# A change to a kernel

A Trainium2 kernel in raw Bass. Each change is traced through the code before it is run; then its result is given, and at the end why.

## The inputs

From the reference program:

~~~python
D_MODEL = 1024
BATCH = 1
SEQ = 256
DEPTH = 2
N_META = 16
BLOCK = 128
SSD_HEADS = 8
SSD_HEAD_DIM = 64
SSD_D = SSD_HEADS * SSD_HEAD_DIM
SSD_GROUPS = 2
SSD_STATE = 64
SSD_CONV = 4
SSD_CONV_DIM = SSD_D + 2 * SSD_GROUPS * SSD_STATE
FOX_HEADS = 4
FOX_HEAD_DIM = 64
FOX_D = FOX_HEADS * FOX_HEAD_DIM
MLA_HEADS = 4
MLA_Q_LORA = 256
MLA_KV_LORA = 128
MLA_NOPE = 64
MLA_ROPE = 32
MLA_V = 64
MLA_D = MLA_HEADS * MLA_V
ROPE_THETA = 10000.0
D_MIX = SSD_D + FOX_D + MLA_D
IN_SIZES = [SSD_D, SSD_CONV_DIM, SSD_HEADS,
            FOX_D, FOX_D, FOX_D, FOX_HEADS,
            MLA_Q_LORA, MLA_KV_LORA, MLA_ROPE]
N_IN = sum(IN_SIZES)
IN_SPLITS = [int(s) for s in np.cumsum(IN_SIZES)[:-1]]
D_FF = 2816
ALPHA = (2 * DEPTH) ** 0.25
BETA = (8 * DEPTH) ** -0.25
EPS = 1e-5
POOL_WIDTH = D_MODEL // 4
FOURIER_WIDTH = D_MODEL // 4
ATTN_WIDTH = D_MODEL // 2
POOL_WINDOWS = (2, 4, 8, 16)
N_POOL_GROUPS = len(POOL_WINDOWS)
POOL_GROUP_DIM = POOL_WIDTH // N_POOL_GROUPS
def setup_inputs(seed=0):
    out = dict(first_inputs(seed))
    for name, value in second_inputs(seed + 1).items():
        if name != "x":
            out[name + "_2"] = value
    return out
def setup_inputs(seed=0):
    import zlib
    import numpy as np
    out = dict(_drawn_inputs(seed))
    spreads = {}
    factors = {'conv_b': 3.887,
     'd_skip': 8.0,
     'ssd_norm_g': 5.646,
     'mla_q_norm_g': 8.0,
     'mla_kv_norm_g': 8.0,
     'lam_k1_2': 5.152,
     'lam_k2_2': 8.0}
    for name, (base, spread) in spreads.items():
        noise = np.random.default_rng([zlib.crc32(name.encode()), seed]).standard_normal(out[name].shape)
        drawn = base * np.exp(spread * noise) if base else spread * noise
        out[name] = __import__('jax').numpy.asarray(drawn.astype(out[name].dtype))
    for name, factor in factors.items():
        out[name] = (out[name] * factor).astype(out[name].dtype)
    return out
~~~

## The kernel

This version passes the check below. Parts that the changes do not touch are left out, as marked.

~~~python
from contextlib import ExitStack
import numpy as np
import concourse.bass as bass
from concourse import mybir
F32 = mybir.dt.float32
F32R = mybir.dt.float32r
ALU = mybir.AluOpType
ACT = mybir.ActivationFunctionType
AX_X = mybir.AxisListType.X
P = 128
D = 1024
KD = D // P
# ... lines 13 to 15 left out
T1 = SEQ + N_META
T2 = SEQ
N1 = T1 + 2
X_PITCH = 288
D_FF = 2816
NF = D_FF // P
HALF_F = NF // 2
# ... lines 23 to 27 left out
UP_PAIRS, DOWN_PAIRS = NF, KD
# ... lines 29 to 130 left out
            lo, hi = max(t - w // 2, 0), min(t + w - w // 2, 256)
            band[g, lo:hi, t] += 1.0 / (hi - lo)
            band[g, t, t] -= 1.0
    put("band", band.reshape(4, 2, P, 256).transpose(2, 0, 1, 3).reshape(P, -1))
    t, s = np.arange(1, P + 1), np.arange(HALF)
    ang = 2 * np.pi * ((t[:, None] * s[None, :]) % 256) / 256
    once = np.where(t == P, 0.5, 1.0)[:, None]
    put("cs", np.cos(ang) * once)
    put("ss", np.where(t[:, None] == P, 0.0, np.sin(ang)))
    m = np.arange(64)
    ang = 2 * np.pi * ((m[:, None] * m[None, :]) % 64) / 64
    ortho = 1.0 / np.sqrt(256 * 64)
    put("ccos", np.kron(np.eye(2), np.cos(ang) * ortho))
    put("csin", np.kron(np.eye(2), -np.sin(ang) * ortho))
    q = np.arange(256)
    absd = np.abs(q[:, None] - q[None, :])
    slopes = [2.0 ** (-8.0 * (i + 1) / ATT_HEADS) for i in range(ATT_HEADS)]
    c[:, CC_W:] = np.concatenate([(-sl / ATT_SCALE * absd).reshape(2, P, 256).transpose(1, 0, 2).reshape(P, -1)
                                  for sl in slopes], axis=1)
    return c
class Signal:
    def __init__(self, sem, per_layer, start):
        self.sem, self.per_layer, self.start = sem, per_layer, start
    def at(self, layer, n):
        return layer * self.per_layer + (n + self.start)
def build(nc, hidden0, w_up, w_down, w_in1, w_out1, w_in2, w_out2, prm1, prm2, consts, out):
    with ExitStack() as ctx:
        def sb(name, shape, dt=F32):
            return ctx.enter_context(nc.sbuf_tensor(name, shape, dt))
        def sem(name):
            return ctx.enter_context(nc.semaphore(name))
        def signal(name, per_layer, start=0):
            return Signal(sem(name), per_layer, start)
        raw = sb("raw", [P, 2, 2 * W_WIDE])
        w_hi = sb("w_hi", [P, 2, 2 * W_WIDE], F32R)
        w_lo = sb("w_lo", [P, 2, 2 * W_WIDE], F32R)
        sb("gap0", [P, 16])
        x_hi_all = sb("x_hi", [P, KD * X_PITCH], F32R)
        sb("gap1", [P, 96])
        x_lo_all = sb("x_lo", [P, KD * X_PITCH], F32R)
        sb("gap2", [P, 16])
        rstd = sb("rstd", [P, T1])
        h = sb("h", [P, KD, T1])
        pj = sb("pj", [P, IN1, T1])
        PLAIN_HALF = KD * X_PITCH + 96
        PLAIN_AT, PLAIN_W = 640, PLAIN_HALF + KD * X_PITCH
        assert 2 * T1 <= PLAIN_AT and PLAIN_AT + PLAIN_W <= IN1 * T1
        plain = nc.alloc_sbuf_tensor_at("plain", [P, PLAIN_W], F32R, offset=nc.sbuf_base - (IN1 * T1 - PLAIN_AT) * 4)
        silu = sb("silu", [P, 2, T1])
        prod = sb("prod", [P, 2, T1])
        prm = sb("prm", [P, PRM_W])
        cst = sb("cst", [P, CC_W])
        std = sb("std", [P, 2, T1])
        h_sum = sb("h_sum", [P, T1])
        sq_sum = sb("sq_sum", [P, T1])
        neg_mean = sb("neg_mean", [P, T1])
        kept = sb("kept", [P, 2 * KD])
        small = sb("small", [P, 96])
        hid_hi_all = sb("hid_hi", [P, NF * T1], F32R)
        hid_lo_all = sb("hid_lo", [P, NF * T1], F32R)
# ... lines 191 to 196 stand in the diff
        def take(*shape):
            n = int(np.prod(shape))
            a = scr[:, used[0]:used[0] + n]
            used[0] += n
            assert used[0] <= SCRATCH
            if len(shape) == 2:
                a = a.rearrange("p (a b) -> p a b", a=shape[0])
            if len(shape) == 3:
                a = a.rearrange("p (a b c) -> p a b c", a=shape[0], b=shape[1])
            return a
        def con(name, w=128, rows=slice(0, P)):
            return cst[rows, CC[name]:CC[name] + w]
        def par(table, name, k=0, w=1, rows=slice(0, P)):
            return prm[rows, table[name] + k:table[name] + k + w]
# ... lines 211 to 226 stand in the diff
                       for at, src, w, n in ((CC_FIRST, CC_FIRST, CC["rest"] - CC_FIRST, 8), (CC["after"], CC_W, AL_W, 4))
                       for i in range(n)]
        ident = con("ident")
        H_PIECES = ((0, 2), (2, 4), (4, KD))
        HEAD = KD // 2
        CLOCK_STEPS = 6
        OUT_PARTS = ((0, 1), (1, 3), (3, 5), (5, 7), (7, 8))
        def first_part(buffer, u, k0, k1):
            return buffer[:, 0, u * W_NARROW + k0 * P:u * W_NARROW + k1 * P]
        h_in = [sem("h_in0"), sem("h_in1"), sem("h_in2")]
        head_landed = sem("head_landed")
        head_hi = sem("head_hi")
        head_lo = sem("head_lo")
        gained = sem("gained")
        consts_in = sem("consts_in")
        prm_in = sem("prm_in")
        prm_free = sem("prm_free")
        stored = sem("stored")
        raw_landed = [sem("raw_landed0"), sem("raw_landed1")]
        hi_done = sem("hi_done")
        lo_done = sem("lo_done")
        unit_used = sem("unit_used")
        xh_first = sem("xh_first")
        x_ready = sem("x_ready")
        gate_ready = sem("gate_ready")
        silu_done = sem("silu_done")
        up_free = sem("up_free")
        hid_ready = sem("hid_ready")
        resid_ready = sem("resid_ready")
        mean_ready = sem("mean_ready")
        kept_ready = sem("kept_ready")
        mean_negated = sem("mean_negated")
        pairs_levelled = sem("pairs_levelled")
        first_products = sem("first_products")
        first_casts = sem("first_casts")
        ones_set = sem("ones_set")
        half_landed = sem("half_landed")
        plain_high_done = sem("plain_high_done")
        plain_ready = sem("plain_ready")
        square_mean = sem("square_mean")
        neg_ready = sem("neg_ready")
        prod_ready = sem("prod_ready")
        cast_done = sem("cast_done")
        prm1_free = sem("prm1_free")
        h_summed = sem("h_summed")
        sq_summed = sem("sq_summed")
        ln_sq = sem("ln_sq")
        rms_sq = sem("rms_sq")
        var_ready = sem("var_ready")
        std_ready = sem("std_ready")
        normed = sem("normed")
        out_ready = sem("out_ready")
        h_ready = sem("h_ready")
        h_scaled = sem("h_scaled")
        spread = sem("spread")
        rows_copied = sem("rows_copied")
        xh_ready = sem("xh_ready")
        CREDIT, START = 2, 1
        NH = FOX_HEADS + MLA_HEADS
        PAIRS = NH // 2
# ... lines 287 to 387 left out
        cat_hi2 = hid_hi_all[:, 0:KD * T2].rearrange("p (k t) -> p k t", k=KD)
        cat_lo2 = hid_lo_all[:, 0:KD * T2].rearrange("p (k t) -> p k t", k=KD)
        early = [scr[:, at + KD // 2 * T2 + 512 * i:at + KD // 2 * T2 + 512 * (i + 1)]
                 for at in (0, NF * T1) for i in range(2)]
# ... lines 392 to 398 left out
        used[0] = NF * T1 + KD * T2
# ... lines 400 to 437 left out
        def _(sp):
# ... lines 439 to 448 left out
            def ffn(q, turn0, next_src, next_width):
                section(turn0, UP_T, lambda i: w_up[q * NF + i], W_NARROW, lambda i: w_down[q * KD + i], W_WIDE)
                section(turn0 + UP_T, DOWN_T, lambda i: w_down[q * KD + i], W_WIDE, next_src, next_width)
            def layer(l, turn0, sec, q, w_in, n_in, w_out):
# ... lines 453 to 458 left out
                section(turn0 + sec["out"], OUTB // 4, wout, W_NARROW, lambda i: w_up[(q + 1) * NF + i], W_NARROW)
                ffn(q + 1, turn0 + sec["ffn2"], lambda i: w_up[(q + 2) * NF + i], W_NARROW)
# ... lines 461 to 485 left out
        def _(pe):
# ... lines 487 to 514 left out
            def opening_pair():
# ... lines 516 to 518 left out
                for k in range(HEAD):
                    pe.wait_ge(xh_first, k + 1)
                    for u in range(2):
                        step(w_hi, x_hi, u, k, start=k == 0)
                pe.wait_ge(head_lo, 2)
                for k in range(HEAD):
                    pe.wait_ge(x_ready, k + 1)
                    for u in range(2):
                        step(w_lo, x_hi, u, k)
                        step(w_hi, x_lo, u, k)
                pe.wait_ge(lo_done, 2)
                for k in range(HEAD, KD):
                    pe.wait_ge(x_ready, k + 1)
                    for u in range(2):
                        step(w_lo, x_hi, u, k)
                        step(w_hi, x_lo, u, k)
                        last = step(w_hi, x_hi, u, k, stop=k == KD - 1)
                        if k == KD - 1:
                            last.then_inc(unit_used, 1)
            def up(q, turn0, event, T, before={}, opening=False):
                pe.wait_ge(up_free, q * NF + (CREDIT - 1))
# ... lines 540 to 543 left out
                pe.wait_ge(up_free, q * NF + CREDIT)
                for u in range(2):
                    narrow_unit(turn0, 1, u, ps[:, 2 + u, 0:T], T, before=before if u == 0 else {})
                with pe.Fori(0, (UP_T - 1) // 2) as half:
                    for i in range(4):
                        f, j = half * 4 + (2 + i), i % 2
                        pe.wait_ge(up_free, q * NF + f + (CREDIT - 1))
                        for u in range(2):
                            narrow_unit(turn0 + half * 2 + (1 + i // 2), j, u, ps[:, 2 * j + u, 0:T], T)
            def level_up(q, turn0, norm, T):
# ... lines 554 to 556 left out
                pe.wait_ge(up_free, q * NF + (CREDIT - 1))
                first_pair(turn0, LEVEL_NORM[norm], 0, N, xs,
                           {5: lambda: mean(norm, T), 7: lambda: level_variance(norm, T)}, ready=plain_ready)
                pe.wait_ge(up_free, q * NF + CREDIT)
                for u in range(2):
                    unit(turn0, 1, u)
                with pe.Fori(0, (UP_T - 1) // 2) as half:
                    for i in range(4):
                        f, j = half * 4 + (2 + i), i % 2
                        pe.wait_ge(up_free, q * NF + f + (CREDIT - 1))
                        for u in range(2):
                            unit(turn0 + half * 2 + (1 + i // 2), j, u)
            def crossing_up(q, turn0, event, norm, T):
                N, xs = T + 2, (plain_hi, plain_lo)
                pe.wait_ge(up_free, q * NF + (CREDIT - 1))
                first_pair(turn0, LEVEL_NORM[norm], 0, N, xs,
                           {1: lambda: mean_of_parts(norm, T), 3: lambda: variance_of_parts(norm, T)}, ready=plain_ready)
                pe.wait_ge(up_free, q * NF + CREDIT)
                for u in range(2):
                    narrow_unit(turn0, 1, u, ps[:, 2 + u, 0:N], N, xs)
                pe.wait_ge(up_free, q * NF + (CREDIT + 1))
                first_pair(turn0 + 1, event, 0, T, None, {k + 2: lambda k=k: first_square(k) for k in range(KD - 2)})
                last_squares()
                pe.wait_ge(up_free, q * NF + (CREDIT + 2))
                for u in range(2):
                    narrow_unit(turn0 + 1, 1, u, ps[:, 2 + u, 0:T], T)
                with pe.Fori(2, UP_T) as it:
                    for j in range(2):
                        pe.wait_ge(up_free, q * NF + it * 2 + (j - 1 + CREDIT))
# ... lines 586 to 619 left out
            def down(q, turn0, resid, T):
                ha, hb = hid_of(T)
                def turn(it):
                    for j in range(2):
                        pe.wait_ge(resid_ready, resid * KD + it * 2 + (j - 1 + CREDIT))
                        for u in range(2):
                            if isinstance(it, int) and j == 0:
                                pe.wait_ge(hid_ready, q * NF + (u + 1) * HALF_F)
                            pe.wait_ge(lo_done, turn0 * 4 + it * 4 + (2 * j + u + 1))
                            for c in range(HALF_F):
                                f = u * HALF_F + c
                                col = u * W_WIDE + c * P
                                last = three(ps[:, 4 + j, 0:T], j, slice(col, col + P),
                                             ha[:, f, 0:T], hb[:, f, 0:T], f == 0, f == NF - 1)
# ... lines 634 to 643 left out
            def mixer1(l, turn0, event):
                m0 = first_token(l, FQ[0])
                def block(i):
# ... lines 647 to 649 left out
                    narrow_unit(turn0 + i // 4, (i // 2) % 2, i % 2, ps[:, i % IN_BANKS, 0:N1 - m], N1 - m,
                                (x_hi[:, :, m:N1], x_lo[:, :, m:N1]))
# ... lines 652 to 951 left out
                    pe.wait_ge(v_ready.sem, v_ready.at(l, hh + 1))
                    if hh == 0:
                        pe.wait_ge(x_ready, (event + 1) * KD + 2)
                    if hh == 2:
                        pe.wait_ge(nm2_ready.sem, nm2_ready.at(l, 4 * ATT_HEADS))
                    if hh == 3:
                        pe.wait_ge(att_cat.sem, att_cat.at(l, 2))
                    dst = ps[:, O2_BANK[hh], 256 * (hh % 2):256 * (hh % 2) + T2]
                    for k in range(2):
                        last = mm(dst, vtok[:, k, P * hh:P * hh + P], attn_t[:, hh % 2, k, :], start=k == 0, stop=k == 1)
                    last.then_inc(o2_ready.sem, 1)
                def mean_squares(pair):
                    pe.wait_ge(proj2_ready.sem, proj2_ready.at(l, (14, 16)[pair]))
                    for hh in (2 * pair, 2 * pair + 1):
                        pe.wait_ge(o2_sq.sem, o2_sq.at(l, hh + 1))
                        last = mm(ps[:, SS2_BANK[pair], 256 * (hh % 2):256 * (hh % 2) + T2], con("ones128"), sqo[:, hh, :],
                                  start=True, stop=True)
                    last.then_inc(o2_ss.sem, 1)
                first_pair(turn0, event, 0, T2)
                rms_mean_square(norm)
                block(2)
                block(3)
                block(4)
                feature_sums()
                block(5)
                att_s(0)
                block(6)
                token_sums()
                block(7)
                att_s(1)
                block(8)
                block(9)
                att_t(0)
                att_s(2)
                block(10)
                fourier_out()
                block(11)
                att_s(3)
                v_transposes(0)
                block(12)
                att_t(1)
                att_o(0)
                v_transposes(1)
                block(13)
                att_o(1)
                v_transposes(2)
                block(14)
                att_t(2)
                v_transposes(3)
                mean_squares(0)
                block(15)
                att_o(2)
                att_t(3)
                def last_output():
                    att_o(3)
                def last_means():
                    mean_squares(1)
                    window_means()
                return {1: a_transposes, 2: last_output, 3: last_means, 4: pool_out}
            pe.nop().then_inc(unit_used, START)
            pe.wait_ge(ones_set, 1)
            for n in range(CLOCK_STEPS):
                mm(ps[:, 7, 0:T2], rstd[:, 0:P], rstd[:, 0:T2], start=True, stop=True)
            for l in range(DEPTH):
                t0, q, r0 = l * TURNS1, l * 2, l * 3
                T = OUT_T[l]
                if l == 0:
                    up(q, t0 + SEC1["ffn1"], 0, T1, opening=True)
                else:
                    level_up(q, t0 + SEC1["ffn1"], r0 - 1, T1)
                pe.wait_ge(consts_in, 16)
                down(q, t0 + SEC1["ffn1"] + UP_T, r0, T1)
                pe.wait_ge(prm_in, l * 16 + 16)
                last_heads = mixer1(l, t0 + SEC1["in"], l * 2 + 1)
                out_proj(t0 + SEC1["out"], l * 2 + 2, r0 + 1, T, (x_hi, x_lo), OUT1_BANK, last_heads)
                level_up(q + 1, t0 + SEC1["ffn2"], r0 + 1, T)
# ... lines 1028 to 1033 stand in the diff
                    up(q, t0 + SEC2["ffn1"], e0, T2, {1: lambda: rms_mean_square(l * 3)})
# ... lines 1035 to 1041 stand in the diff
            last_mean_square()
        @block.scalar
        def _(act):
            fn = nc.scalar.activation
            def hi_unit(j, u, width):
                c = slice(u * width, (u + 1) * width)
                fn(w_hi[:, j, c], raw[:, j, c], ACT.Copy).then_inc(hi_done, 1)
            def split_hi(turn, j, width, wait_slot=True):
                act.wait_ge(raw_landed[j], turn * 16 + 16)
                if wait_slot:
                    act.wait_ge(unit_used, turn * 4 + (2 * j - 2 + START))
                for u in range(2):
                    hi_unit(j, u, width)
            def hi_next(unit):
                j, u = (unit // 2) % 2, unit % 2
                act.wait_ge(raw_landed[j], (unit // 4) * 16 + 16)
                act.wait_ge(unit_used, unit - 3 + START)
                hi_unit(j, u, W_NARROW)
            def second_pair(turn, u):
                act.wait_ge(raw_landed[1], turn * 16 + 16)
                act.wait_ge(unit_used, turn * 4 + (u - 1 + START))
                hi_unit(1, u, W_NARROW)
            def load_log_exp():
                nc.scalar.add_instruction(mybir.InstLoadActFuncSet(name=nc.get_next_instruction_name(), ins=[], outs=[],
                                                                   act_func_set_id=LOG_EXP_SET))
            def split_next(turn, j, width):
                split_hi(turn + j, 1 - j, width)
            def first_cast(it, j, T):
                act.wait_ge(first_products, it * 2 + j + 1)
                f = slice(it * 2 + j, it * 2 + j + 1)
                src = pj[:, j:j + 1, 0:T] if it == 0 else prod[:, j:j + 1, 0:T]
                fn(hid_of(T)[0][:, f, 0:T], src, ACT.Copy).then_inc(first_casts, 1)
            def up(q, turn0, T, crossing=False):
                def turn(it, next_width):
                    first = isinstance(it, int) and it == 0
                    second = crossing and isinstance(it, int) and it == 1
                    if first:
                        split_next(turn0, 1, W_NARROW)
                    for j in range(2):
                        if not (first or second):
                            split_next(turn0 + it, j, W_NARROW if j == 0 else next_width)
                        act.wait_ge(gate_ready, q * NF + it * 2 + (j + 1))
                        fn(silu[:, j, 0:T], silu[:, j, 0:T], ACT.Silu).then_inc(silu_done, 1)
                    if second:
                        for j in range(2):
                            first_cast(it, j, T)
                if crossing:
                    crossing_up(q, turn0, T)
                    turn(1, W_NARROW)
                else:
                    turn(0, W_NARROW)
                with act.Fori(2 if crossing else 1, UP_T - 1) as it:
                    turn(it, W_NARROW)
                turn(UP_T - 1, W_WIDE)
            def high(table, gain, k, T, N):
                fn(x_of(N)[0][:, k, 0:T], h[:, k, T1 - T:T1], ACT.Identity, scale=par(table, gain, k)).then_inc(xh_ready, 1)
            def square(norm, resid, m, T):
                act.wait_ge(resid_ready, resid * KD + (m + 1 + CREDIT))
                if isinstance(m, int):
                    dst, src = pj[:, KD + m, 0:T], h[:, m, T1 - T:T1]
                else:
# ... lines 1103 to 1209 left out
            def level_up(q, turn0, level, T):
# ... lines 1211 to 1214 left out
                def pair(it, j, width):
# ... lines 1216 to 1219 left out
                    act.wait_ge(gate_ready, q * NF + it * 2 + (j + 1))
# ... lines 1221 to 1223 left out
                    act.wait_ge(prod_ready, level * NF + it * 2 + (j + 1))
# ... lines 1225 to 1237 left out
            def before_mixer_down(turn0, norm, T):
                for m in range(KD):
                    last = m == KD - 1
                    split_next(turn0 + m // 2, m % 2, W_NARROW if last else W_WIDE)
                    if last:
                        for n, name in enumerate(("ln1b", "ln1g")):
                            fn(x_hi[:, :, T + n:T + n + 1], par(P1, name, 0, KD).rearrange("p (k a) -> p k a", a=1), ACT.Copy)
# ... lines 1245 to 1260 left out
            def crossing_up(q, turn0, T):
# ... lines 1262 to 1277 left out
                for j in range(2):
                    act.wait_ge(gate_ready, q * NF + (j + 1))
# ... lines 1280 to 1283 left out
            def mixer1(l, turn0):
# ... lines 1285 to 1351 left out
                def o_high(pair):
# ... lines 1353 to 1358 left out
                    fn(x_hi[:, O_SLOT[pair], 0:T], src, ACT.Copy).then_inc(cat_hi.sem, 1)
# ... lines 1360 to 1368 left out
                def residual(*chunks):
                    for k in chunks:
# ... lines 1371 to 1373 left out
                def ssd_high(c):
                    act.wait_ge(ssd_cat.sem, ssd_cat.at(l, c + 1))
                    fn(x_hi[:, SSD_SLOT + c, 0:OUT_T[l]], pj[:, c, T1 - OUT_T[l]:T1], ACT.Copy).then_inc(cat_hi.sem, 1)
# ... lines 1377 to 1518 left out
                def att_high(hh):
                    act.wait_ge(att_cat.sem, att_cat.at(l, hh + 1))
                    fn(cat_hi2[:, 4 + hh, :], pj[:, Q[hh], 0:T2], ACT.Copy).then_inc(cat2_hi.sem, 1)
                weights(4)
                lambda_exp()
                weights(5)
                weights(6)
                weights(7)
                f_tokens()
                weights(8)
                weights(9)
                cosine_sums()
                exps(0)
                weights(10)
                weights(11)
                exps(1)
                weights(12)
                at_copy(0)
                exps(2)
                weights(13)
                fourier_high()
                weights(14)
                v_tokens(0)
                exps(3)
                weights(15)
                at_copy(1)
                v_tokens(1)
                weights(16)
                square_o(0)
                square_o(1)
                v_tokens(2)
                weights(17)
                at_copy(2)
                v_tokens(3)
                rstd_o((0, 1))
                weights(18)
                weights(19)
                at_copy(3)
                square_o(2)
                a_tokens()
                att_high(0)
                att_high(1)
                square_o(3)
                rstd_o((2,))
                rstd_o((3,))
                att_high(2)
                window_means()
                att_high(3)
                pool_high()
            def opening(landed, k0, k1, done, pieces):
                act.wait_ge(landed, 16)
                for u in range(2):
                    fn(first_part(w_hi, u, k0, k1), first_part(raw, u, k0, k1), ACT.Copy).then_inc(done, 1)
                for i in pieces:
                    act.wait_ge(h_in[i], 16)
                    for k in range(*H_PIECES[i]):
                        fn(x_hi[:, k, 0:T1], h[:, k, :], ACT.Copy).then_inc(xh_first, 1)
            opening(head_landed, 0, HEAD, head_hi, (0, 1))
            opening(raw_landed[0], HEAD, KD, hi_done, (2,))
            act.wait_ge(half_landed, 16)
            hi_unit(1, 0, W_NARROW)
            act.wait_ge(raw_landed[1], 16)
            hi_unit(1, 1, W_NARROW)
            for l in range(DEPTH):
                t0, q, r0 = l * TURNS1, l * 2, l * 3
                T = OUT_T[l]
                if l == 0:
                    up(q, t0 + SEC1["ffn1"], T1)
                else:
                    level_up(q, t0 + SEC1["ffn1"], LEVEL_UP[q], T1)
                act.wait_ge(consts_in, 16)
                act.wait_ge(prm_in, l * 16 + 16)
                before_mixer_down(t0 + SEC1["ffn1"] + UP_T, r0, T1)
                level_norm(r0, t0 + SEC1["in"], T1)
                mixer1(l, t0 + SEC1["in"])
                before_level_out_proj(t0 + SEC1["out"], r0 + 1, "ln2g", "ln2b", T)
                level_norm(r0 + 1, t0 + SEC1["ffn2"], T)
                level_up(q + 1, t0 + SEC1["ffn2"], LEVEL_UP[q + 1], T)
                if l < DEPTH - 1:
                    before_level_down(t0 + SEC1["ffn2"] + UP_T, r0 + 2, "ln3g", "ln3b", T)
                    level_norm(r0 + 2, t0 + TURNS1, T)
                else:
                    before_level_down(t0 + SEC1["ffn2"] + UP_T, r0 + 2, "crossg", "crossb", T)
                    crossing_norm(r0 + 2, t0 + TURNS1, T)
# ... lines 1603 to 1619 stand in the diff
                    last_down(t0 + SEC2["ffn2"] + UP_T, r0 + 2, s0 + 2)
                root(n0 + 2, T2, "eps2")
        @block.vector
        def _(dve):
            v = nc.vector
            def split_lo(turn, j, width):
                for u in range(2):
                    lo_unit(turn, j, u, width)
            def lo_unit(turn, j, u, width):
                dve.wait_ge(hi_done, turn * 4 + (2 * j + u + 1))
                c = slice(u * width, (u + 1) * width)
                v.tensor_tensor(w_lo[:, j, c], raw[:, j, c], w_hi[:, j, c].bitcast(F32), ALU.subtract)\
                    .then_inc(lo_done, 1)
            def lo_next(unit):
                lo_unit(unit // 4, (unit // 2) % 2, unit % 2, W_NARROW)
            def split_next(turn, j, width):
                split_lo(turn + j, 1 - j, width)
            def up(q, turn0, T, *last_waits, crossing=False):
                ha, hb = hid_of(T)
                def take(it, j):
                    gate, upb, half = ps[:, 2 * j, :], ps[:, 2 * j + 1, :], prod[:, j, 0:T]
                    dve.wait_ge(unit_used, turn0 * 4 + it * 4 + (2 * j + 1 + START))
                    v.tensor_tensor(silu[:, j, 0:T], gate[:, 0:T], rstd[:, 0:T], ALU.mult).then_inc(gate_ready, 1)
                    dve.wait_ge(unit_used, turn0 * 4 + it * 4 + (2 * j + 2 + START))
                    v.scalar_tensor_tensor(out=half, in0=upb[:, 0:T], scalar=0.5, in1=rstd[:, 0:T],
                                           op0=ALU.mult, op1=ALU.mult).then_inc(up_free, 1)
                def product(it, j):
                    return pj[:, j:j + 1, 0:T] if it == 0 else prod[:, j:j + 1, 0:T]
                def multiply(it, j):
                    dve.drain()
                    dve.wait_ge(silu_done, q * NF + it * 2 + (j + 1))
                    v.tensor_tensor(product(it, j), prod[:, j:j + 1, 0:T], silu[:, j:j + 1, 0:T], ALU.mult)\
                        .then_inc(first_products, 1)
                def low_product(it, j):
                    f = slice(it * 2 + j, it * 2 + j + 1)
                    dve.wait_ge(first_casts, it * 2 + j + 1)
                    v.tensor_tensor(hb[:, f, 0:T], product(it, j), ha[:, f, 0:T].bitcast(F32), ALU.subtract)\
                        .then_inc(hid_ready, 1)
                def give(it, j):
                    half = prod[:, j, 0:T]
                    dve.drain()
                    dve.wait_ge(silu_done, q * NF + it * 2 + (j + 1))
                    v.tensor_tensor(half, half, silu[:, j, 0:T], ALU.mult)
                    f = it * 2 + j
                    f = slice(f, f + 1) if isinstance(f, int) else bass.ds(f, 1)
                    src = prod[:, j:j + 1, 0:T]
                    dve.drain()
                    v.tensor_copy(ha[:, f, 0:T], src)
                    dve.drain()
                    v.tensor_tensor(hb[:, f, 0:T], src, ha[:, f, 0:T].bitcast(F32), ALU.subtract)\
                        .then_inc(hid_ready, 1)
                def turn(it, next_width):
                    first = isinstance(it, int) and it == 0
                    if first:
                        split_next(turn0, 1, W_NARROW)
                    for j in range(2):
                        if not first:
                            split_next(turn0 + it, j, W_NARROW if j == 0 else next_width)
                        take(it, j)
                        give(it, j)
# ... lines 1680 to 1777 left out
            def level_up(q, turn0, level, T):
                ha, hb = hid_of(T)
                def pair(it, j, width):
# ... lines 1781 to 1796 left out
                    dve.wait_ge(silu_done, q * NF + it * 2 + (j + 1))
# ... lines 1798 to 1803 left out
                    dve.wait_ge(cast_done, level * NF + it * 2 + (j + 1))
# ... lines 1805 to 1858 left out
            def before_mixer_down(l, turn0, T, gains=None, offsets=None):
                for m in range(KD):
# ... lines 1861 to 1870 left out
                    if last:
                        dve.wait_ge(xh_ready, l * KD + 1)
                        for n, name in enumerate(("ln1b", "ln1g")):
                            col = slice(T + n, T + n + 1)
                            v.tensor_tensor(x_lo[:, :, col], par(P1, name, 0, KD).rearrange("p (k a) -> p k a", a=1),
                                            x_hi[:, :, col].bitcast(F32), ALU.subtract)
# ... lines 1877 to 1948 left out
            def mixer1(l, turn0):
# ... lines 1950 to 2078 left out
                def o_low(pair):
# ... lines 2080 to 2082 left out
                    v.tensor_tensor(x_lo[:, k, 0:T], src,
                                    x_hi[:, k, 0:T].bitcast(F32), ALU.subtract).then_inc(x_ready, 1)
                def ssd_low(c):
                    dve.wait_ge(cat_hi.sem, cat_hi.at(l, SSD_SLOT + c + 1))
                    T, k = OUT_T[l], SSD_SLOT + c
                    v.tensor_tensor(x_lo[:, k, 0:T], pj[:, c, T1 - T:T1], x_hi[:, k, 0:T].bitcast(F32), ALU.subtract)\
# ... lines 2089 to 2270 left out
                weights(6)
                scale(4)
                weights(7)
                scale(5)
                weights(8)
                maxima(0)
                scale(6)
                weights(9)
                scale(7)
                weights(10)
                mirrored_sums()
                difference(0)
                scale(8)
                weights(11)
                maxima(1)
                scale(9)
                weights(12)
                maxima(2)
                scale(10)
                weights(13)
                difference(1)
                scale(11)
                fourier_low()
                weights(14)
                maxima(3)
                scale(12)
                weights(15)
                difference(2)
                scale(13)
                weights(16)
                difference(3)
                scale(14)
                weights(17)
                norm_o(0)
                norm_o(1)
                scale(15)
                weights(18)
                weights(19)
                att_low(0)
                att_low(1)
                norm_o(2)
                norm_o(3)
                att_low(2)
                att_low(3)
                pool_low()
            v.memset(rstd[:], 1.0).then_inc(ones_set, 1)
            v.memset(small[:], 1.0)
            v.memset(decays[:, :, TRI[2]:S_W], 0.0)
            dve.nop().then_inc(up_free, CREDIT)
            dve.nop().then_inc(resid_ready, CREDIT)
            def opening(k0, k1, hi, lo, pieces):
                for u in range(2):
                    dve.wait_ge(hi, u + 1)
                    v.tensor_tensor(first_part(w_lo, u, k0, k1), first_part(raw, u, k0, k1),
                                    first_part(w_hi, u, k0, k1).bitcast(F32), ALU.subtract).then_inc(lo, 1)
                for i in pieces:
                    for k in range(*H_PIECES[i]):
                        dve.wait_ge(xh_first, k + 1)
                        v.tensor_tensor(x_lo[:, k, 0:T1], h[:, k, :], x_hi[:, k, 0:T1].bitcast(F32), ALU.subtract)\
                            .then_inc(x_ready, 1)
            opening(0, HEAD, head_hi, head_lo, (0, 1))
            opening(HEAD, KD, hi_done, lo_done, (2,))
            split_lo(0, 1, W_NARROW)
            for l in range(DEPTH):
                t0, q, r0 = l * TURNS1, l * 2, l * 3
                T = OUT_T[l]
                ln2 = par(P1, "ln2g", 0, KD), par(P1, "ln2b", 0, KD)
                if l == 0:
                    up(q, t0 + SEC1["ffn1"], T1)
                    dve.wait_ge(prm_in, l * 16 + 16)
                    before_mixer_down(l, t0 + SEC1["ffn1"] + UP_T, T1)
                else:
                    level_up(q, t0 + SEC1["ffn1"], LEVEL_UP[q], T1)
                    dve.wait_ge(prm_in, l * 16 + 16)
                    before_mixer_down(l, t0 + SEC1["ffn1"] + UP_T, T1, kept[:, 0:KD], kept[:, KD:2 * KD])
                level_norm(r0, t0 + SEC1["in"], T1)
                dve.wait_ge(consts_in, 16)
                mixer1(l, t0 + SEC1["in"])
                dve.wait_ge(h_ready, l * KD + (KD + START))
                before_level_out_proj(t0 + SEC1["out"], LEVEL_NORM[r0 + 1], "ln2g", "ln2b", T)
                level_norm(r0 + 1, t0 + SEC1["ffn2"], T)
                level_up(q + 1, t0 + SEC1["ffn2"], LEVEL_UP[q + 1], T)
                if l < DEPTH - 1:
                    v.tensor_copy(kept[:], par(P1, "ln3g", 0, 2 * KD))
                    level_down(t0 + SEC1["ffn2"] + UP_T, T, *ln2, after=(LEVEL_NORM[r0 + 2], "ln3g", "ln3b"))
                    dve.drain().then_inc(prm1_free, 1)
                    level_norm(r0 + 2, t0 + TURNS1, T)
                else:
                    cross_columns()
                    level_down(t0 + SEC1["ffn2"] + UP_T, T, *ln2, after=(LEVEL_NORM[r0 + 2], "crossg", "crossb"))
                    crossing_norm(r0 + 2, t0 + TURNS1, T)
# ... lines 2362 to 2378 stand in the diff
                    last_down(t0 + SEC2["ffn2"] + UP_T)
                root(n0 + 2)
                dve.drain().then_inc(prm_free, 1)
            for k0, k1 in OUT_PARTS:
                dve.wait_ge(gained, k1)
                part = pj[:, k0:k1, 0:T2]
                v.tensor_tensor(part, part, rstd[:, 0:T2].rearrange("p (a t) -> p a t", a=1).broadcast_to([P, k1 - k0, T2]),
                                ALU.mult).then_inc(out_ready, 1)
        @block.gpsimd
        def _(pool):
            def level_sums(norm, T, n_chunks=KD):
                for k in range(1, n_chunks):
                    pool.wait_ge(resid_ready, norm * KD + (k + 1 + CREDIT))
                    one = nc.gpsimd.tensor_tensor(h_sum[:, 0:T], h[:, 0, T1 - T:T1] if k == 1 else h_sum[:, 0:T],
                                                  h[:, k, T1 - T:T1], ALU.add)
                    if k == n_chunks - 1:
                        one.then_inc(h_summed, 1)
                    pool.wait_ge(ln_sq, norm * KD + (k + 1))
                    two = nc.gpsimd.tensor_tensor(sq_sum[:, 0:T], squares[0][:, 0:T] if k == 1 else sq_sum[:, 0:T],
                                                  squares[k][:, 0:T], ALU.add)
                    if k < n_chunks - 1:
                        pool.drain()
                two.then_inc(sq_summed, 1)
            def rms_norm_sums(norm, n_chunks=KD):
                for k in range(1, n_chunks):
                    pool.wait_ge(rms_sq, norm * KD + (k + 1))
                    last = nc.gpsimd.tensor_tensor(sq_sum[:, 0:T2], pj[:, KD, 0:T2] if k == 1 else sq_sum[:, 0:T2],
                                                   pj[:, KD + k, 0:T2], ALU.add)
                    if k < n_chunks - 1:
                        pool.drain()
                last.then_inc(sq_summed, 1)
            def fold_tokens(l):
                pool.wait_ge(proj2_ready.sem, proj2_ready.at(l, F0 + 2))
                early_half, late_half = pj[:, F0:F0 + 2, 1:P + 1], pj[:, F0:F0 + 2, T2 - 1:P - 1:-1]
                nc.gpsimd.tensor_tensor(fold[:, 0, :, :], early_half, late_half, ALU.add)
                nc.gpsimd.tensor_tensor(fold[:, 1, :, :], early_half, late_half, ALU.subtract).then_inc(folded.sem, 1)
            def latent_sum(l):
                pool.wait_ge(mla_sq.sem, mla_sq.at(l, 1))
                nc.gpsimd.tensor_tensor(lat_sq[:, 1, :], lat_sq[:, 1, :], lat_sq[:, 2, :], ALU.add).then_inc(mla_sum.sem, 1)
            def spread_rows(l):
                pool.wait_ge(rows_ready.sem, rows_ready.at(l, 1))
                if l > 0:
                    pool.wait_ge(spread, l * 16 * len(TILES))
                for e, row in enumerate(ROW_GROUP):
                    nc.gpsimd.dma_start(row_copy[:, e, :], row_cum[row:row + SSD_HEADS // 2, :]).then_inc(rows_copied, 16)
                pool.wait_ge(rows_copied, (l + 1) * 16 * len(ROW_GROUP))
                for i, (t, n) in enumerate(TILES):
                    nc.gpsimd.dma_start(decays[0:n, :, TRI[i]:TRI[i] + TRI_W[i]],
                                        row_copy.rearrange("a b t -> (a b) t")[:, t:T1].partition_broadcast(n))\
                        .then_inc(spread, 16)
            def residual(l):
                for n in range(KD + 1):
                    pool.wait_ge(proj_scaled.sem, proj_scaled.at(l, min(RESID_BLOCK + n, IN1)))
                    if n < KD:
                        nc.gpsimd.tensor_tensor(h[:, n, :], h[:, n, :], neg_mean[:], ALU.add)
                    if n > 0:
                        nc.gpsimd.tensor_tensor(h[:, n - 1, :], h[:, n - 1, :], rstd[:], ALU.mult).then_inc(h_scaled, 1)
                    pool.drain()
            pool.nop().then_inc(h_ready, START)
            pool.wait_ge(hid_ready, 2)
# ... lines 2439 to 2451 left out
            for n, (dst, src, w) in enumerate(CONST_PARTS):
                pool.wait_ge(hid_ready, 2 * DEPTH * NF + CONST_PAIR + CONST_STEP * n)
# ... lines 2454 to 2469 left out
def kernel(**inputs):
# ... lines 2471 to 2475 left out
    w_up = np.zeros((len(ffn) * NF + PAD_PAIRS, P, 2 * W_NARROW), f32)
    w_down = np.zeros((len(ffn) * KD, P, 2 * W_WIDE), f32)
    for n, (s, f, l) in enumerate(ffn):
        w_up[n * NF:(n + 1) * NF, :, 0:W_NARROW] = blocks_of(a[f"{f}_w_gate{s}"][l], KD)
        w_up[n * NF:(n + 1) * NF, :, W_NARROW:] = blocks_of(a[f"{f}_w_up{s}"][l], KD)
        w_down[n * KD:(n + 1) * KD] = blocks_of(a[f"{f}_w_down{s}"][l], NF)
# ... lines 2482 to 2559 left out
~~~

## The check

Each version is built for the chip and then run in the instruction-level simulator with its race detector on. The run must end, and the outputs must be finite and agree with the reference within bounds. A version can fail by a data race, a semaphore race, a deadlock, NaN or inf, wrong values, a read of memory that it has not written, or a refusal by the build. The simulator fills memory that was never written with NaN and refuses most reads of bytes that still belong to an earlier tile.

## Change 1, to the kernel above

~~~diff
--- before.py
+++ after.py
@@ -191,6 +191,8 @@
         HID_BYTES = NF * T1 * 4
         hid_at = nc.sbuf_base - 2 * HID_BYTES
         SCRATCH = 2 * NF * T1
+        X_LAYOUT = ((0, 0, T1), (16, 48, T2), (48, 80, T2), (112, 16, T2), (48, 16, T2), (112, 80, T2))
+        HID_LAYOUT = ((0, 0, T1), (80, 80, T2), (80, 112, T2), (64, 96, T2))
         scr = nc.alloc_sbuf_tensor_at("scratch", [P, SCRATCH], F32, offset=hid_at)
         ps = ctx.enter_context(nc.psum_tensor("ps", [P, 8, 512], F32))
         used = [0]
@@ -211,16 +213,21 @@
         def chunks(buffer, n, pitch):
             return buffer[:, 0:n * pitch].rearrange("p (k t) -> p k t", k=n)
         x_hi, x_lo = chunks(x_hi_all, KD, X_PITCH), chunks(x_lo_all, KD, X_PITCH)
-        xt_hi, xt_lo = chunks(x_hi_all, KD, T2), chunks(x_lo_all, KD, T2)
+        stage = [0]
         hid_hi, hid_lo = chunks(hid_hi_all, NF, T1), chunks(hid_lo_all, NF, T1)
-        hidt_hi, hidt_lo = chunks(hid_hi_all, NF, T2), chunks(hid_lo_all, NF, T2)
         plain_hi, plain_lo = (chunks(plain[:, i * PLAIN_HALF:i * PLAIN_HALF + KD * X_PITCH], KD, X_PITCH) for i in range(2))
         squares = [pj[:, 0, :], pj[:, 1, :], std[:, 1, :], silu[:, 0, :], silu[:, 1, :], prod[:, 0, :], prod[:, 1, :],
                    std[:, 0, :]]
         def x_of(T):
-            return (xt_hi, xt_lo) if T == T2 else (x_hi, x_lo)
+            if T != T2:
+                return x_hi, x_lo
+            at_hi, at_lo, pitch = X_LAYOUT[stage[0]]
+            return chunks(x_hi_all[:, at_hi:], KD, pitch), chunks(x_lo_all[:, at_lo:], KD, pitch)
         def hid_of(T):
-            return (hidt_hi, hidt_lo) if T == T2 else (hid_hi, hid_lo)
+            if T != T2:
+                return hid_hi, hid_lo
+            at_hi, at_lo, pitch = HID_LAYOUT[stage[0] // 3 * 2 + (1 if stage[0] % 3 else 0)]
+            return chunks(hid_hi_all[:, at_hi:], NF, pitch), chunks(hid_lo_all[:, at_lo:], NF, pitch)
         row_copy = nc.dram_tensor("row_copy", (SSD_HEADS // 2, 2, T1), F32, kind="Internal").ap()
         CONST_PAIR, CONST_STEP = 4, 1
         CONST_PARTS = [(at + i * (w // n), src + i * (w // n), w // n)
@@ -1028,6 +1035,7 @@
                 down(q + 1, t0 + SEC1["ffn2"] + UP_T, r0 + 2, T)
             for l in range(DEPTH):
                 t0, q, e0, r0 = l * TURNS2 + BLOCK2_TURN, l * 2 + 2 * DEPTH, l * 4 + EVENT2, l * 3 + 3 * DEPTH
+                stage[0] = 3 * l
                 if l == 0:
                     crossing_up(q, t0 + SEC2["ffn1"], e0, 3 * DEPTH - 1, T2)
                 else:
@@ -1035,7 +1043,9 @@
                 down(q, t0 + SEC2["ffn1"] + UP_T, r0, T2)
                 pe.wait_ge(prm_in, l * 16 + (16 * DEPTH + 16))
                 pe.wait_ge(consts_in, 16 * (1 + len(CONST_PARTS)))
+                stage[0] = 3 * l + 1
                 pieces = mixer2(l, t0 + SEC2["in"], e0 + 1, l * 3 + 1)
+                stage[0] = 3 * l + 2
                 out_proj(t0 + SEC2["out"], e0 + 2, r0 + 1, T2, (cat_hi2, cat_lo2), OUT2_BANK, pieces, CAT_ORDER)
                 up(q + 1, t0 + SEC2["ffn2"], e0 + 3, T2, {1: lambda: rms_mean_square(l * 3 + 2)})
                 down(q + 1, t0 + SEC2["ffn2"] + UP_T, r0 + 2, T2)
@@ -1603,17 +1613,21 @@
             for l in range(DEPTH):
                 t0, q, r0 = l * TURNS2 + BLOCK2_TURN, l * 2 + 2 * DEPTH, l * 3 + 3 * DEPTH
                 n0, s0 = l * 3 + NORM2, l * 3 + 1
+                stage[0] = 3 * l
                 up(q, t0 + SEC2["ffn1"], T2, crossing=l == 0)
                 act.wait_ge(prm_in, l * 16 + (16 * DEPTH + 16))
+                stage[0] = 3 * l + 1
                 down(t0 + SEC2["ffn1"] + UP_T, r0, True, s0, T2, "mixg")
                 second_pair(t0 + SEC2["in"], 1)
                 root(n0, T2, "eps2")
                 mixer2(l, t0 + SEC2["in"])
+                stage[0] = 3 * l + 2
                 out_proj(t0 + SEC2["out"], r0 + 1, True, s0 + 1, T2, "ffn2g")
                 second_pair(t0 + SEC2["ffn2"], 1)
                 root(n0 + 1, T2, "eps2")
                 up(q + 1, t0 + SEC2["ffn2"], T2)
                 if l < DEPTH - 1:
+                    stage[0] = 3 * l + 3
                     down(t0 + SEC2["ffn2"] + UP_T, r0 + 2, True, s0 + 2, T2, "nextg")
                     second_pair(t0 + TURNS2, 1)
                 else:
@@ -2362,17 +2376,21 @@
             for l in range(DEPTH):
                 t0, q = l * TURNS2 + BLOCK2_TURN, l * 2 + 2 * DEPTH
                 n0, x0 = l * 3 + NORM2, l * 3 + DEPTH + 1
+                stage[0] = 3 * l
                 up(q, t0 + SEC2["ffn1"], T2, (prm_in, l * 16 + (16 * DEPTH + 16)), crossing=l == 0)
+                stage[0] = 3 * l + 1
                 down(t0 + SEC2["ffn1"] + UP_T, 1.0, T2, x0, "mixg")
                 lo_unit(t0 + SEC2["in"], 1, 1, W_NARROW)
                 root(n0)
                 dve.wait_ge(consts_in, 16 * (1 + len(CONST_PARTS)))
                 mixer2(l, t0 + SEC2["in"])
+                stage[0] = 3 * l + 2
                 out_proj(t0 + SEC2["out"], 1.0, T2, OUT2_BANK, x0 + 1, "ffn2g")
                 lo_unit(t0 + SEC2["ffn2"], 1, 1, W_NARROW)
                 root(n0 + 1)
                 up(q + 1, t0 + SEC2["ffn2"], T2)
                 if l < DEPTH - 1:
+                    stage[0] = 3 * l + 3
                     down(t0 + SEC2["ffn2"] + UP_T, 1.0, T2, x0 + 2, "nextg")
                     lo_unit(t0 + TURNS2, 1, 1, W_NARROW)
                 else:
~~~

### Trace

1. The hunks in order.
 - Hunk 1 adds two tables of (hi offset, lo offset, pitch): `X_LAYOUT` with six entries and `HID_LAYOUT` with four.
 - Hunk 2 removes the fixed T2 views. `x_of(T2)` and `hid_of(T2)` now index the tables by a single Python cell, `stage[0]`, which starts at 0.
 - Hunk 3 sets `stage[0] = 3 * l` in the second block's loop in the PE function.
 - Hunk 4 sets 3l+1 before `mixer2` and 3l+2 before `out_proj` there.
 - Hunk 5 (scalar) sets 3l before `up`, 3l+1 before `down`, 3l+2 before `out_proj`, and 3l+3 before the non-final last `down`.
 - Hunk 6 (vector) does the same as hunk 5.
 - No semaphore, PSUM bank or wait changes. The memory touched is `x_hi_all`, `x_lo_all`, `hid_hi_all` and `hid_lo_all`.

2. Bounds. T1 = 256+16 = 272, T2 = 256, KD = 8, NF = 22.
 - The x buffers hold 8·288 = 2304 elements. The T1 pitch needs 8·272 = 2176. The largest shifted hi view ends at 112+2048 = 2160, and the largest lo view at 80+2048 = 2128. All fit.
 - The hid buffers hold 22·272 = 5984. The T1 pitch uses exactly 5984. Shifted views end at 80+5632 = 5712 and 64+5632 = 5696 for hi, and at 5712 and 5728 for lo or for the 80/112 variant at 112+5632 = 5744. They fit, so no tensor grows.

3. Table indices. With `stage[0] // 3 * 2 + (1 if stage[0] % 3 else 0)`, stages 0, 1, 2, 3, 4, 5 give hid entries 0, 1, 1, 2, 3, 3. The largest stage is 3·1+2 = 5, since `3 * l + 3` is set only for l = 0. Both tables cover the range. All offsets are multiples of 4 bytes as F32R elements, so operand alignment holds.

4. Block 2, producer against consumer for x.
 - Vector and scalar build the mixer input in `down(... "mixg")` at stage 3l+1, and PE reads it in `mixer2` at 3l+1.
 - They build the ffn2 input in `out_proj(... "ffn2g")` at 3l+2, and PE's `up(q + 1, ...)` runs at 3l+2.
 - The next layer's input is written in `down(... "nextg")` at stage 3, and PE at l = 1 reads at `3 * l` = 3.
 - These agree.

5. Block 2, hid.
 - The ffn1 `up` on scalar and vector is at stage 3l, and PE's first `down` also sees 3l. The `ha, hb = hid_of(T)` at the head of PE's `down` is evaluated when `down` is called, so it sees the current value.
 - For ffn2, `up(q + 1...)` is at 3l+2, and PE's second `down` is at 3l+2.
 - On vector the `ha, hb` binding is made inside `up`, before the later reassignment.
 - These agree too.

6. Does the new placement overlap the concatenation buffer while it is live? `cat_hi2` covers `hid_hi_all[:, 0:KD * T2]`, that is 0..2048, and PE's `out_proj` reads it. The ffn2 `up` writes f=0 at 80..336. Its inputs are PSUM results of PE matmuls issued after `out_proj`, guarded by `dve.wait_ge(unit_used, ...)`. The Trainium skill's TensorE page states that matmuls complete in program order. The count therefore covers the cat reads.

7. Which value does `stage[0]` have while block 1 is emitted? The cell is shared by all the engine functions, and these are emitted one after another into one Python process: sp, pe, scalar, vector, pool.
 - PE's function begins at stage 0, because only `stage = [0]` has run. Its block 1 loop over l uses stage 0. Its block 2 loop then leaves `stage[0]` at 3·1+2 = 5.
 - The scalar function opens with its own block 1 loop. The only assignments the diff adds there are inside the second loop, so scalar's block 1 sees 5. It leaves 5 again.
 - Vector's block 1 also sees 5. No hunk resets the cell between functions.

8. Does any block 1 code call the T2 views? Layer l uses `T = OUT_T[l]`. The definition of `OUT_T` is left out, but several lines point to T2 at the last layer. `ssd_high` slices `pj[:, c, T1 - OUT_T[l]:T1]`. The branch `l < DEPTH - 1` else goes to `crossing_norm(r0 + 2, ..., T)`. PE's matching `crossing_up(q, ..., 3 * DEPTH - 1, T2)` consumes it with T2. So at l = 1, `level_up(q + 1, t0 + SEC1["ffn2"], LEVEL_UP[q + 1], T)` runs with T = 256.

9. Following q+1 = 3.
 - Vector's `level_up` begins with `ha, hb = hid_of(T)`. With stage 5 this is `HID_LAYOUT[3]` = (64, 96, 256). Chunk f of hi sits at 64+256f, and of lo at 96+256f.
 - PE's `down(q + 1, t0 + SEC1["ffn2"] + UP_T, r0 + 2, T)` calls `hid_of(T)` at stage 0, giving (0, 0, 272). Chunk f is read at 272f in both buffers.
 - First chunk: written 64..320, read 0..256. Tokens come out shifted by 64, and the first 64 columns are stale.
 - Middle, f = 10: hi written 2624..2880, read 2720..2976, a mix of chunks 10 and 11.
 - Last, f = 21: hi written 5440..5696, read 5712..5968, wholly stale.
 - Lo chunk 0 is at 96..352 and read at 0..256, so the lo correction does not match its hi part either.
 - The matmul multiplies w_down rows by the wrong hidden values.

10. Does the mismatch first surface as a race?
 - PE at u = 0 waits for `hid_ready` ≥ 3·22+11, yet its f = 10 read reaches element 2976, in vector's chunk 11 (hi 2880..3136). That needs a twelfth product.
 - The next wait is `lo_done` at turn0·4+1. Vector raises it in `split_next` for the last up turn, by the printed `up` pattern, after chunks through about 19 are issued. VectorE is strict FIFO.
 - The pipelined body of `level_up` is left out, so the exact position is not visible. Chunk 11 lies far behind it, and `cast_done` waits bring ScalarE's casts in before the lo subtraction.
 - For u = 1 the wait is for all 22. A race is not shown.

11. Does it surface as unwritten memory or NaN? Elements 5696..5984 of hi, and the gaps at the front, were written by the T1-wide ffn of layer 1 (q = 2, T = 272, 22 chunks fill 5984), or by mixer scratch afterwards. The stale contents are initialized and ordinarily finite. No wait count depends on addresses, so nothing hangs.

12. Forecast. Block 2 is consistent across engines. The fault is certain on every schedule if `OUT_T[1]` is T2. In block 1, layer 1, second ffn, vector (and scalar) write the hidden tile at stage 5's placement, while PE reads it at stage 0's. The residual then carries shifted and stale products into every later norm. The run should end with finite but wrong outputs. A race through the displaced chunk edges is the lesser possibility.

Verdict before the run: it gives wrong values (chance of passing: 6 in 100).

### Result

The version read memory that it had not written, or went out of bounds.

~~~text
RuntimeError: Attempt to read data for sbuf tensor hid_hi (id: 28) accessed memory that's potentially conflicting with
  - scratch_50 (line 196, 
~~~

## Trying a fix

Steps 7 to 9 found it: scalar inherits PE's final stage 5, and vector the 5 that scalar leaves again. The message, cut after "line 196," (the scratch allocation), reports a read of hid_hi (id 28) conflicting with scratch_50, as step 9's stale chunks would. Both functions must start at stage 0.

~~~diff
--- before.py
+++ after.py
@@ -1053,4 +1053,5 @@
         @block.scalar
         def _(act):
+            stage[0] = 0
             fn = nc.scalar.activation
             def hi_unit(j, u, width):
@@ -1636,4 +1637,5 @@
         @block.vector
         def _(dve):
+            stage[0] = 0
             v = nc.vector
             def split_lo(turn, j, width):
~~~

Each reset runs before its function emits block 1, so layer 1's second ffn writes hidden chunks at 272f, where PE's stage 0 view reads them. Block 2's own assignments stay and agree by steps 4 and 5. No count and no space total changes. The remaining risk is a left-out reader or scratch user in block 2 that expects the old packed T2 views, or a race at a shifted edge that the first fault hid. The printed code favours a pass. Chance of passing: 85 in 100.

The patched version passed the check.

The pass confirms that resetting both functions to 0 removes the refused read; the patched version was not run on a chip. The patch cures the fault and gives up no overlap and no part of the change. T2 at layer 1 rests on the left-out `OUT_T`. Scalar's writes in its `level_up` and the uses of the scratch also stand in left-out lines. Neither reset was tested alone.

## Why change 1 failed

The deciding rule is the check's own: most reads of bytes that still belong to another tensor are refused. It applies because `scr` is allocated over the bytes of `hid_hi` and `hid_lo`, so any element that the displaced writes miss may still be owned by scratch.

Before the change, `hidt_hi` and `hidt_lo` were fixed views. Writer and reader used the same addresses in whatever order the functions were emitted.

A chip would be harmed as well: by the code's addresses, it would multiply shifted and leftover values (not run).

The trace in hindsight. Steps 7 to 9 reached the cause. Step 11 went wrong. It called the uncovered elements "initialized and ordinarily finite" and asked only about unwritten memory and NaN, not about ownership. The stated check also refuses "most reads of bytes that still belong to an earlier tile", and `scr = nc.alloc_sbuf_tensor_at("scratch", ... offset=hid_at)` puts a second tensor over `hid_hi`. Step 11 itself mentions mixer scratch, so the printed code was enough to suspect a refusal at the first read of an element that scratch had written last, before any output could be compared. Step 12 and the verdict inherit the error: they forecast a run that ends with finite but wrong outputs, while the run stopped at a refused read.

Step 6 gave 80..336 as the first ffn2 chunk. That holds for l = 0; at l = 1 the high part is at 64..320. Its conclusion is not affected. The race that step 10 weighed was not shown.

To carry over. When views come from a mutable Python cell shared by engine functions emitted in turn, list its value at every call in each function, including earlier loops the change leaves alone. Where a second tensor aliases the buffer, ask which tensor last wrote the elements that the new writer misses: if it was the alias, this check can refuse the read before any wrong value is compared.
